# A change to a kernel

A Trainium2 kernel in Tile for eight cores. Each change is traced through the code before it is run; then its result is given, and at the end why.

## The inputs

From the reference program:

~~~python
D_MODEL = 2048
BATCH = 1
SEQ = 256
DEPTH = 1
CHUNK = 64
M_WIDTH = D_MODEL // 2
R_WIDTH = D_MODEL - M_WIDTH
M_HEADS = 4
M_HEAD_DIM = M_WIDTH // M_HEADS
R_BLOCKS = 8
R_BLOCK_DIM = R_WIDTH // R_BLOCKS
CONV_WIDTH = 4
LRU_C = 8.0
N_GROUPS = 4
EXPERTS_PER_GROUP = 8
N_EXPERTS = N_GROUPS * EXPERTS_PER_GROUP
TOP_K = 2
D_EXPERT = D_MODEL // 4
MOE_BLOCK = 128
EPS = 1e-6
IN_SPLITS = [M_WIDTH, M_WIDTH, M_WIDTH, M_WIDTH, M_HEADS, M_HEADS, R_WIDTH, R_WIDTH]
IN_WIDTH = sum(IN_SPLITS)
kernel_name = 'hybrid_mlstm_rglru_hmoe_block'
_first_inputs = setup_float32
_narrow_inputs = setup_float32
~~~

The reference program's inputs, by name, type and shape, before any split over the cores:

~~~text
x: bfloat16 [1, 256, 2048]
c: bfloat16 [1, 2048]
w_ada: bfloat16 [1, 2048, 12288]
b_ada: bfloat16 [1, 12288]
w_in: bfloat16 [1, 2048, 6152]
b_gates: bfloat16 [1, 8]
conv_qk: bfloat16 [1, 4, 2048]
mh_norm_g: bfloat16 [1, 1024]
lru_conv_w: bfloat16 [1, 4, 1024]
lru_conv_b: bfloat16 [1, 1024]
w_lru_a: bfloat16 [1, 8, 128, 128]
b_lru_a: bfloat16 [1, 1024]
w_lru_x: bfloat16 [1, 8, 128, 128]
b_lru_x: bfloat16 [1, 1024]
lru_lambda: bfloat16 [1, 1024]
lru_norm_g: bfloat16 [1, 1024]
w_out: bfloat16 [1, 2048, 2048]
w_group: bfloat16 [1, 2048, 4]
b_group: bfloat16 [1, 4]
w_router: bfloat16 [1, 2048, 32]
b_router: bfloat16 [1, 32]
w_e_gate: bfloat16 [1, 32, 2048, 512]
w_e_up: bfloat16 [1, 32, 2048, 512]
w_e_down: bfloat16 [1, 32, 512, 2048]
final_g: bfloat16 [2048]
~~~

## The kernel

This version passes the check below. Parts that the changes do not touch are left out, as marked.

~~~python
import numpy as np
from contextlib import ExitStack
from concourse import bass, mybir
BF = mybir.dt.bfloat16
F32 = mybir.dt.float32
I32 = mybir.dt.int32
OP = mybir.AluOpType
AF = mybir.ActivationFunctionType
AX = mybir.AxisListType
A4 = ("core_a", "core_b")
A8 = ("core_a", "core_b", "hbm")
ALL = [list(range(8))]
EPS = 1e-6
LN64 = 4.1588830833596715
def input_shard_spec():
    return {
        "mh_norm_g": (None, A4),
        "lru_conv_w": (None, None, A4),
        "lru_conv_b": (None, A4),
        "b_lru_a": (None, A4),
        "b_lru_x": (None, A4),
        "lru_lambda": (None, A4),
# ... lines 23 to 30 left out
def kernel(tc, ins, outs):
    nc = tc.nc
    V, S, G, T, Y = nc.vector, nc.scalar, nc.gpsimd, nc.tensor, nc.sync
# ... lines 34 to 39 left out
    h4 = pid // 2
    par = pid % 2
    with tc.sbuf_pool(name="cst", bufs=1) as cst, tc.sbuf_pool(name="wring", bufs=11) as wring, \
            tc.sbuf_pool(name="big", bufs=3) as big, tc.sbuf_pool(name="sm", bufs=2) as sm, \
            tc.psum_pool(name="pa", bufs=4) as pa, tc.psum_pool(name="pb", bufs=4) as pb:
        def bank(pool=pb):
            return pool.tile([128, 512], F32, name="bank")
        def wtile():
            return wring.tile([128, 4096], BF, name="w")
        def bigt(dt=BF):
            return big.tile([128, 4096], BF, name="bigt")
        ag1 = cst.tile([128, 8, 4], F32, name="ag1")
        agh = cst.tile([128, 8, 38], F32, name="agh")
        yall = cst.tile([128, 8, 2, 256], BF, name="yall")
        x1all = cst.tile([128, 8, 2, 256], BF, name="x1all")
        lgall = cst.tile([128, 8, 2, 37], F32, name="lgall")
        rs = yall
        fin = x1all
        fss = cst.tile([128, 8, 2], F32, name="fss")
        stream = []
        def dep(inst, other, sync=False):
            tc.add_manual_dep(inst.ins, other.ins.name, mybir.DependencyInfo(mybir.DependencyClass.Sync if sync else mybir.DependencyClass.NoSync, mybir.DependencyReason.DATA), reason="order")
        def bulk1(out, in_, **kw):
            d = Y.dma_start(out=out, in_=in_, **kw)
            if len(stream) >= 4:
                dep(d, stream[-4], True)
            stream.append(d)
        def bulk(out, in_, split, **kw):
            for q in range(4):
                if split == 1 and out.shape[1] == 2:
                    o, i = out[:, q // 2, (q % 2) * 1024:(q % 2 + 1) * 1024], in_[:, q // 2, (q % 2) * 1024:(q % 2 + 1) * 1024]
                else:
                    w = out.shape[1] // 4
                    o, i = out[:, q * w:(q + 1) * w], in_[:, q * w:(q + 1) * w]
                bulk1(o, i, **kw)
        def table(name, after):
            p = S.preload_act_table_set(name)
            if after is not None:
                dep(p, after)
            return p
        cT = cst.tile([128, 16], BF, name="cT")
        Y.dma_start(out=cT[:], in_=ins["c"][0].rearrange("(p a) -> p a", a=16))
        prow = cst.tile([14, 256], BF, name="prow")
        cq = ins["conv_qk"][0].rearrange("j (g c) -> j g c", g=2)
        Y.dma_start(out=prow[0:4, :], in_=cq[:, 0, bass.ds(h4 * 256, 256)])
        x_sb = big.tile([128, 2, 2048], BF, name="bigt")
# ... lines 86 to 88 left out
        idf = cst.tile([128, 128], F32, name="idf")
        G.memset(idf[:], 0.0)
        G.affine_select(out=idf[:], in_=idf[:], compare_op=OP.not_equal, fill=1.0, base=0, pattern=[[-1, 128]], channel_multiplier=1)
        brow = cst.tile([6, 256], BF, name="brow")
# ... lines 93 to 98 left out
        wada = {}
        def load_ada(s):
            t = wtile()
            v = t[:].rearrange("p (a c) -> p a c", c=256)
            bulk(v, wav[:, :, s, bass.ds(pid, 1), :].rearrange("p a r c -> p a (r c)"), 8)
            wada[s] = v
        load_ada(1)
        load_ada(0)
        wr = cst.tile([128, 2, 36], BF, name="wr")
        bg = cst.tile([1, 8], BF, name="bg")
        brt = cst.tile([1, 36], BF, name="brt")
        fgb = cst.tile([128, 256], BF, name="fgb")
        wlr = cst.tile([128, 2, 2, 128], BF, name="wlr")
        oh = cst.tile([128, 16], F32, name="oh")
        xsh = cst.tile([128, 2, 256], BF, name="xsh")
        wiv = ins["w_in"][0].rearrange("(a p) c -> p a c", p=128)
        c0 = par * 4104
        def load_in(c, cond=None):
            t = wtile()
            v = t[:].rearrange("p (a c) -> p a c", c=256)
            kw = {} if cond is None else dict(cond=cond)
            bulk(v, wiv[:, :, bass.ds(c, 256)], 8, **kw)
            return v
        evn = par < 1
        wA = load_in(h4 * 256 + c0)
        wB = load_in(h4 * 256 + c0 + 1024)
        wg = cst.tile([128, 16, 8], BF, name="wg")
# ... lines 126 to 130 left out
        wD = load_in(h4 * 256 + 3072, evn)
        wC = load_in(h4 * 256 + 2048, evn)
# ... lines 133 to 158 left out
        idb = cst.tile([128, 128], BF, name="idb")
        V.tensor_copy(idb[:], idf[:])
        onef = cst.tile([128, 128], F32, name="onef")
        V.memset(onef[:], 1.0)
        oneb = cst.tile([128, 256], BF, name="oneb")
        V.memset(oneb[:], 1.0)
        e6 = cst.tile([6, 6, 2], BF, name="e6")
        V.memset(e6[:], 0.0)
        V.tensor_copy(e6[:, :, 0], idf[0:6, 0:6])
        upf = cst.tile([128, 128], F32, name="upf")
        G.affine_select(out=upf[:], in_=onef[:], compare_op=OP.is_ge, fill=0.0, base=0, pattern=[[1, 128]], channel_multiplier=-1)
        sub = cst.tile([128, 128], BF, name="sub")
        G.affine_select(out=sub[:], in_=oneb[:, 0:128], compare_op=OP.is_gt, fill=0.0, base=0, pattern=[[1, 128]], channel_multiplier=-1)
        neg = cst.tile([128, 128], F32, name="neg")
        V.tensor_scalar(neg[:], upf[:], -1e30, 1e30, OP.mult, OP.add)
        iot = cst.tile([128, 256], BF, name="iot")
        G.iota(iot[:], pattern=[[1, 256]], base=1, channel_multiplier=0, allow_small_or_imprecise_dtypes=True)
        epst = cst.tile([128, 3], F32, name="epst")
# ... lines 177 to 179 left out
        eps = epst[:, 0:1]
        def rsq(out, ssum, scale, tb=None):
            i = S.activation(out, ssum, AF.Ln, bias=eps, scale=scale)
            if tb is not None:
                dep(i, tb)
            return S.activation(out, out, AF.Exp, scale=-0.5)
        with tc.collective(replica_groups=ALL, sems=11, shared_outs=[ag1[:], agh[:], yall[:], x1all[:], lgall[:], fss[:]]) as cc:
            ct = sm.tile([128, 16], F32, name="ct")
# ... lines 188 to 191 left out
            cs = sm.tile([128, 16], F32, name="cs")
            V.tensor_tensor(cs[:], ct[:], cT[:], OP.mult)
            chl = cst.tile([128, 16, 2], BF, name="chl")
            V.tensor_copy(chl[:, :, 0], cs[:])
            V.tensor_tensor(chl[:, :, 1], cs[:], chl[:, :, 0], OP.subtract)
            mod = cst.tile([128, 6, 2], F32, name="mod")
            def adaln(segs, after=None):
                p = bank()
                pv = p[:, 0:24].rearrange("p (s i k) -> p s i k", s=6, i=2)
                for s in segs:
                    for i in range(2):
                        m = T.matmul(pv[:, s, i, :], brow[:, i * 128:(i + 1) * 128], e6[:, s, :], start=True, stop=False)
                        if after is not None:
                            dep(m, after)
                        for a in range(16):
                            after_ = T.matmul(pv[:, s, i, :], wada[s][:, a, i * 128:(i + 1) * 128], chl[:, a, :], start=False, stop=(a == 15))
                lo, hi = min(segs), max(segs) + 1
                V.tensor_reduce(mod[:, lo:hi, :].rearrange("p s i -> p (s i)"), pv[:, lo:hi].rearrange("p s i k -> p (s i) k"), AX.X, OP.add)
                return after_
            ss = cst.tile([128, 3], F32, name="ss")
            rst = cst.tile([128, 2], F32, name="rst")
            sq = big.tile([128, 2, 2048], BF, name="bigt")
# ... lines 214 to 219 left out
            for t in range(2):
                V.tensor_scalar(xn[:, t], x_sb[:, t], rst[:, t:t + 1], None, OP.mult)
            xT_t = bigt()
            xT = xT_t[:].rearrange("p (a c) -> p a c", c=256)
            lastT = None
            for g in range(4):
                pt = bank(pa)
                pv = pt[:].bitcast(BF).rearrange("p (a t c) -> p a t c", a=4, t=2)
                for k in range(4):
                    for t in range(2):
                        i = T.transpose(pv[:, k, t, :], xn[:, t, (4 * g + k) * 128:(4 * g + k + 1) * 128], idb[:])
                        if lastT is not None:
                            dep(i, lastT)
                        lastT = i
                if g % 2 == 0:
                    V.tensor_copy(xT_t[:, g * 1024:(g + 1) * 1024], pt[:].bitcast(BF))
                else:
                    S.copy(xT_t[:, g * 1024:(g + 1) * 1024], pt[:].bitcast(BF))
                if g == 0:
                    lastT = adaln([1], lastT)
                if g == 2:
                    lastT = adaln([0], lastT)
            my1 = cst.tile([128, 4], F32, name="my1")
            V.tensor_scalar(my1[:, 0:2], mod[:, 1, :], 1.0, None, OP.add)
            V.tensor_copy(my1[:, 2:4], mod[:, 0, :])
            inc = cc.remote_dma_broadcast_einops(ag1[:], my1[:], remote_sem=cc.sems[0], repeat="R p f -> S p R f")
            warm = bank()
            for _ in range(14):
                i = T.matmul(warm[:, 0:256], idb[:], xT[:, 0], start=True, stop=True)
                dep(i, lastT)
                lastT = i
            mxs = ExitStack()
            mx = mxs.enter_context(tc.sbuf_pool(name="mx", bufs=1, reuse_waits="tile"))
            pc = cst.tile([128, 2, 14], F32, name="pc")
            ptp = bank()
            for i in range(2):
                T.transpose(ptp[:].bitcast(BF)[:, i * 14:(i + 1) * 14], prow[:, i * 128:(i + 1) * 128], idb[0:14, 0:14])
            V.tensor_copy(pc[:].rearrange("p i c -> p (i c)"), ptp[:].bitcast(BF)[:, 0:28])
            dg = mx.tile([128, 2, 2, 4, 128], BF, name="dg")
            for k in range(2):
                for i in range(2):
                    for j in range(4):
                        G.tensor_scalar(dg[:, k, i, j], idb[:], pc[:, i, 4 * k + j:4 * k + j + 1], None, OP.mult)
            ls = cst.tile([128, 2], F32, name="ls")
            lab = sm.tile([128, 2], F32, name="lab")
            V.scalar_tensor_tensor(lab[:], pc[:, :, 12], -1.0, pc[:, :, 12], OP.mult, OP.max)
            S.activation(lab[:], lab[:], AF.Exp, scale=-1.0)
            S.activation(lab[:], lab[:], AF.Ln, bias=onef[:, 0:1])
            V.scalar_tensor_tensor(ls[:], pc[:, :, 12], 0.0, lab[:], OP.min, OP.subtract)
            V.tensor_scalar(ls[:], ls[:], 4.0, None, OP.mult)
            rawA = mx.tile([128, 2, 259], BF, name="rawA")
            rawB = mx.tile([128, 2, 259], BF, name="rawB")
            V.memset(rawA[:, :, 0:3], 0.0)
            V.memset(rawB[:, :, 0:3], 0.0)
            cc.wait_inc(cc.sems[0], inc, acquire=[ag1[:]])
            hnT_t = bigt()
            hnT = hnT_t[:].rearrange("p (a c) -> p a c", c=256)
            for a in range(16):
                r, i = a // 2, a % 2
                if a % 4 != 3:
                    V.tensor_scalar(hnT[:, a], xT[:, a], ag1[:, r, i:i + 1], ag1[:, r, 2 + i:3 + i], OP.mult, OP.add)
                else:
                    S.activation(hnT[:, a], xT[:, a], AF.Identity, bias=ag1[:, r, 2 + i:3 + i], scale=ag1[:, r, i:i + 1])
            def inproj(w, raw, after):
                ps = [bank(pa), bank(pa)]
                for a in range(16):
                    for i in range(2):
                        m = T.matmul(ps[i][:, 0:256], w[:, a, i * 128:(i + 1) * 128], hnT[:, a], start=(a == 0), stop=(a == 15))
                        if after is not None:
                            dep(m, after)
                            after = None
                V.tensor_copy(raw[:, 0, 3:259], ps[0][:, 0:256])
                S.copy(raw[:, 1, 3:259], ps[1][:, 0:256])
                return m
            def conv(k, raw, p):
                for i in range(2):
                    for j in range(4):
                        T.matmul(p[:, i * 256:(i + 1) * 256], dg[:, k, i, j, :], raw[:, i, j:j + 256], start=(j == 0), stop=(j == 3))
            m = inproj(wA, rawA, lastT)
            gp = bank()
            for t in range(2):
                dep(T.matmul(gp[:, t * 8:t * 8 + 8], oneb[0:1, 0:128], bg[0:1, :], start=True, stop=False), m)
                for a in range(16):
                    T.matmul(gp[:, t * 8:t * 8 + 8], hnT[:, a, t * 128:(t + 1) * 128], wg[:, a, :], start=False, stop=(a == 15))
            cvA = bank()
            conv(0, rawA, cvA)
            inproj(wB, rawB, None)
            ysend = cst.tile([128, 2, 256], BF, name="ysend")
            gm = mx.tile([128, 2, 2, 4], F32, name="gm")
            V.tensor_tensor(gm[:].rearrange("p t k c -> p (t k) c"), gp[:, 0:16].rearrange("p (t c) -> p t c", c=4),
                            oh[:, 8:12].unsqueeze(1).broadcast_to([128, 4, 4]), OP.mult)
            gif = mx.tile([128, 2, 2], F32, name="gif")
            V.tensor_reduce(gif[:].rearrange("p t k -> p (t k)"), gm[:].rearrange("p t k c -> p (t k) c"), AX.X, OP.add)
            ig, fg = gif[:, :, 0], gif[:, :, 1]
            lf = mx.tile([128, 2], F32, name="lf")
            ab = mx.tile([128, 2], F32, name="ab")
            V.scalar_tensor_tensor(ab[:], fg, -1.0, fg, OP.mult, OP.max)
            S.activation(ab[:], ab[:], AF.Exp, scale=-1.0)
            S.activation(ab[:], ab[:], AF.Ln, bias=onef[:, 0:1])
            V.scalar_tensor_tensor(lf[:], fg, 0.0, ab[:], OP.min, OP.subtract)
            lfb = mx.tile([128, 2, 128], F32, name="lfb")
            for t in range(2):
                V.tensor_scalar(lfb[:, t], onef[:], lf[:, t:t + 1], None, OP.mult)
            fp = bank()
            T.matmul(fp[:, 0:1], upf[:], lf[:, 0:1], start=True, stop=True)
            T.matmul(fp[:, 1:2], onef[:], lf[:, 0:1], start=True, stop=False)
            T.matmul(fp[:, 1:2], upf[:], lf[:, 1:2], start=False, stop=True)
            T.matmul(fp[:, 256:384], lfb[:, 0], upf[:], start=True, stop=True)
            T.matmul(fp[:, 384:512], lfb[:, 0], onef[:], start=True, stop=False)
            T.matmul(fp[:, 384:512], lfb[:, 1], upf[:], start=False, stop=True)
            ac = mx.tile([128, 2], F32, name="ac")
            V.tensor_tensor(ac[:], ig, fp[:, 0:2], OP.subtract)
            acb = mx.tile([128, 2], F32, name="acb")
            V.tensor_scalar(acb[:], ac[:], -LN64, None, OP.add)
            dgA = mx.tile([128, 2, 128], F32, name="dgA")
            for t in range(2):
                V.tensor_scalar(dgA[:, t], idf[:], ac[:, t:t + 1], None, OP.mult)
            ap = bank()
            for t in range(2):
                T.matmul(ap[:, t * 128:(t + 1) * 128], onef[:], dgA[:, t], start=True, stop=True)
            zer = mx.tile([128, 256], F32, name="zer")
            V.memset(zer[:], 0.0)
            M = mx.tile([128, 256], F32, name="M")
            V.tensor_tensor_scan(M[:], ap[:, 0:256], zer[:], 0.0, OP.max, OP.max)
            X = mx.tile([128, 3, 128], F32, name="X")
# ... lines 345 to 347 left out
            E = mx.tile([128, 3, 128], F32, name="E")
            S.activation(E[:, 0:2], X[:, 0:2], AF.Exp, bias=acb[:, 0:1], scale=-1.0)
            S.activation(E[:, 2], X[:, 2], AF.Exp, bias=acb[:, 1:2], scale=-1.0)
            emb = mx.tile([128, 256], F32, name="emb")
            V.tensor_tensor(emb[:], M[:], fp[:, 256:512], OP.add)
            lastE = S.activation(emb[:], emb[:], AF.Exp, scale=-1.0)
            xr = mx.tile([128, 2, 256], F32, name="xr")
            xrb = mx.tile([128, 2, 256], BF, name="xrb")
            for i in range(2):
                V.tensor_scalar(xr[:, i], cvA[:, i * 256:(i + 1) * 256], pc[:, i, 9:10], None, OP.add)
                S.activation(xrb[:, i], cvA[:, i * 256:(i + 1) * 256], AF.Identity, bias=pc[:, i, 9:10])
            with tc.If(evn) as cnd:
                tb = table("exp_and_others", lastE)
                cvB = bank()
                conv(1, rawB, cvB)
                qk = []
                for k, p in enumerate((cvA, cvB)):
                    th = mx.tile([128, 512], F32, name=f"th{k}")
                    dep(S.activation(th[:], p[:], AF.Tanh, scale=0.5), tb)
                    qt = mx.tile([128, 2, 256], BF, name=f"qk{k}")
                    V.scalar_tensor_tensor(qt[:].rearrange("p i c -> p (i c)"), th[:], 1.0, p[:], OP.add, OP.mult)
                    qk.append(qt)
                op_ = bank()
                og = mx.tile([128, 2, 256], F32, name="og")
                gh = mx.tile([128, 2], F32, name="gh")
                V.tensor_scalar(gh[:], pc[:, :, 8], 0.5, None, OP.mult)
                for i in range(2):
                    for a in range(16):
                        mo = T.matmul(op_[:, i * 256:(i + 1) * 256], wD[:, a, i * 128:(i + 1) * 128], hnT[:, a], start=(a == 0), stop=(a == 15))
                ta = S.activation(og[:].rearrange("p i c -> p (i c)"), op_[:], AF.Tanh, scale=0.5)
                tb = table("natural_log_exp_and_others", ta)
                for i in range(2):
                    V.tensor_scalar(og[:, i], og[:, i], 1.0, gh[:, i:i + 1], OP.add, OP.mult)
                sp = bank()
                for i in range(2):
                    m = T.matmul(sp[:, 0:256], qk[1][:, i, 0:128], qk[0][:, i, :], start=(i == 0), stop=(i == 1))
                    if i == 0:
                        dep(m, mo)
                for i in range(2):
                    m = T.matmul(sp[:, 256:384], qk[1][:, i, 128:256], qk[0][:, i, 128:256], start=(i == 0), stop=(i == 1))
                P = mx.tile([128, 3, 128], BF, name="P")
                V.tensor_tensor(P[:].rearrange("p a c -> p (a c)"), sp[:, 0:384], E[:].rearrange("p a c -> p (a c)"), OP.mult)
                vp = bank(pa)
                dn = bank(pa)
                va = mx.tile([128, 2, 256], BF, name="va")
                for t in range(2):
                    for a in range(16):
                        m_ = T.matmul(vp[:, t * 256:(t + 1) * 256], hnT[:, a, t * 128:(t + 1) * 128], wC[:, a, :], start=(a == 0), stop=(a == 15))
                        if t == 0 and a == 0:
                            dep(m_, m)
                    if t == 0:
                        V.tensor_copy(va[:, 0], vp[:, 0:256])
                        T.matmul(dn[:, 0:128], oneb[:, 0:128], P[:, 0], start=True, stop=True)
                        T.matmul(dn[:, 128:256], oneb[:, 0:128], P[:, 1], start=True, stop=False)
                        T.matmul(dn[:, 128:256], oneb[:, 0:128], P[:, 2], start=False, stop=True)
                den = mx.tile([128, 256], F32, name="den")
                V.scalar_tensor_tensor(den[:], dn[:, 0:256], -1.0, emb[:], OP.mult, OP.max)
                V.tensor_tensor(den[:], dn[:, 0:256], den[:], OP.max)
                V.scalar_tensor_tensor(den[:], den[:], EPS, den[:], OP.mult, OP.mult)
                S.copy(va[:, 1], vp[:, 256:512])
                nT = bank(pa)
                for i in range(2):
                    vi = [va[:, t, i * 128:(i + 1) * 128] for t in range(2)]
                    T.matmul(nT[:, i * 256:i * 256 + 128], vi[0], P[:, 0], start=True, stop=True)
                    T.matmul(nT[:, i * 256 + 128:i * 256 + 256], vi[0], P[:, 1], start=True, stop=False)
                    T.matmul(nT[:, i * 256 + 128:i * 256 + 256], vi[1], P[:, 2], start=False, stop=True)
                nsq = mx.tile([128, 2, 256], BF, name="nsq")
                S.activation(nsq[:].rearrange("p i c -> p (i c)"), nT[:], AF.Square)
                nog = mx.tile([128, 2, 256], F32, name="nog")
                V.tensor_tensor(nog[:].rearrange("p i c -> p (i c)"), nT[:], og[:].rearrange("p i c -> p (i c)"), OP.mult)
                sn = bank(pa)
                for i in range(2):
                    T.matmul(sn[:, 0:256], oneb[:, 0:128], nsq[:, i], start=(i == 0), stop=(i == 1))
                V.scalar_tensor_tensor(den[:], sn[:, 0:256], 1.0 / 256, den[:], OP.mult, OP.add)
                dep(S.activation(den[:], den[:], AF.Ln, bias=epst[:, 2:3]), tb)
                S.activation(den[:], den[:], AF.Exp, scale=-0.5)
                for i in range(2):
                    V.tensor_tensor(ysend[:, i], nog[:, i], den[:], OP.mult)
            with cnd.Else():
                tb = table("exp_and_others", lastE)
                hb = mx.tile([128, 2, 2], F32, name="hb")
                V.tensor_scalar(hb[:], pc[:, :, 10:12], 0.5, None, OP.mult)
                tg = []
                for k in range(2):
                    p = bank()
                    tt = mx.tile([128, 2, 256], F32, name=f"tg{k}")
                    for i in range(2):
                        T.matmul(p[:, i * 256:(i + 1) * 256], wlr[:, k, i, :], xrb[:, i, :], start=True, stop=True)
                        dep(S.activation(tt[:, i], p[:, i * 256:(i + 1) * 256], AF.Tanh, bias=hb[:, i, k:k + 1], scale=0.5), tb)
                    tg.append(tt)
                la = tg[0]
                aa = mx.tile([128, 2, 256], F32, name="og")
# ... lines 440 to 442 left out
                ge = mx.tile([128, 2, 256], F32, name="th0")
                gq = mx.tile([128, 2, 256], F32, name="th1")
                V.scalar_tensor_tensor(gq[:], gr, 0.044715, gr, OP.mult, OP.mult)
                V.scalar_tensor_tensor(gq[:], gq[:], 1.0, gr, OP.add, OP.mult)
                tl_ = mx.tile([128, 2, 256], F32, name="tl")
                t1 = S.activation(tl_[:], la[:], AF.Tanh, scale=0.5)
                t2 = S.activation(ge[:], gq[:], AF.Tanh, scale=0.7978845608028654)
                tb = table("natural_log_exp_and_others", t2)
                dep(tb, t1)
                V.tensor_scalar(tl_[:], tl_[:], -1.0, 1e-18, OP.mult, OP.max)
                dep(S.activation(tl_[:], tl_[:], AF.Ln), tb)
                S.activation(tl_[:], tl_[:], AF.Exp, scale=0.5)
                dep(S.activation(aa[:], la[:], AF.Exp), tb)
                G.tensor_scalar(ge[:], ge[:], 0.5, 0.5, OP.mult, OP.add)
# ... lines 457 to 461 left out
                ysq = mx.tile([128, 2, 256], BF, name="nsq")
                sp = bank()
                rr = mx.tile([128, 2, 256], F32, name="nog")
# ... lines 465 to 478 left out
            sc2 = cst.tile([128, 2], F32, name="sc2")
            V.tensor_scalar(sc2[:], mod[:, 4, :], 1.0, None, OP.add)
            xshT = cst.tile([128, 2, 256], F32, name="xshT")
# ... lines 482 to 486 left out
            wrf = cst.tile([128, 2, 36], F32, name="wrf")
            V.tensor_copy(wrf[:], wr[:])
            b8 = cst.tile([1, 36], F32, name="b8")
            V.tensor_scalar(b8[:], brt[:], 0.125, None, OP.mult)
            wsc = cst.tile([128, 2, 36], F32, name="wsc")
            for i in range(2):
                V.tensor_scalar(wsc[:, i], wrf[:, i], sc2[:, i:i + 1], None, OP.mult)
            payh = cst.tile([128, 38], F32, name="payh")
# ... lines 495 to 497 left out
            for i in range(2):
                shb = lt.tile([128, 128], F32, name="shb")
# ... lines 500 to 504 left out
            x1T = cst.tile([128, 2, 256], F32, name="x1T")
            x1b = cst.tile([128, 2, 256], BF, name="x1b")
            sqT = lt.tile([128, 2, 256], F32, name="sqT", bufs=1)
            xsT = lt.tile([128, 2, 256], BF, name="xsT", bufs=1)
# ... lines 509 to 518 left out
            pay = cst.tile([128, 2, 37], F32, name="pay")
# ... lines 520 to 535 left out
            rot = [0]
            def nxt():
                rot[0] += 1
                return P8[5 + rot[0] % 3]
            cc.wait_inc(cc.sems[2], inch, acquire=[agh[:]])
            lb = lt.tile([128, 36], F32, name="lb", bufs=1)
            V.tensor_reduce(lb[:], agh[:, :, 2:38].rearrange("p r c -> p c r"), AX.X, OP.add)
            cc.wait_inc(cc.sems[4], incl, acquire=[lgall[:]])
            lg = lt.tile([128, 2, 37], F32, name="lg", bufs=1)
            V.tensor_reduce(lg[:].rearrange("p t c -> p (t c)"), lgall[:].rearrange("p r t c -> p (t c) r"), AX.X, OP.add)
            r2 = cst.tile([128, 2], F32, name="r2")
            rsq(r2[:], lg[:, :, 36], 1.0 / 2048)
            L = lt.tile([128, 2, 36], F32, name="L", bufs=1)
            for t in range(2):
                V.scalar_tensor_tensor(L[:, t], lg[:, t, 0:36], r2[:, t:t + 1], lb[:], OP.mult, OP.add)
            gx = lt.tile([128, 2], F32, name="gx", bufs=1)
            V.tensor_reduce(gx[:], L[:, :, 0:4], AX.X, OP.max)
            ge = lt.tile([128, 2, 4], F32, name="gexp", bufs=1)
            V.tensor_tensor(ge[:], L[:, :, 0:4], gx[:].unsqueeze(2).broadcast_to([128, 2, 4]), OP.subtract)
            pen = lt.tile([128, 2, 4], F32, name="pen", bufs=1)
            V.tensor_scalar(pen[:], ge[:], 0.0, -1e30, OP.is_lt, OP.mult)
            S.activation(ge[:], ge[:], AF.Exp)
            Lm = lt.tile([128, 2, 4, 8], F32, name="Lm", bufs=1)
            for t in range(2):
                V.tensor_tensor(Lm[:, t], L[:, t, 4:36].rearrange("p (g e) -> p g e", g=4), pen[:, t].unsqueeze(2).broadcast_to([128, 4, 8]), OP.add)
            m8 = lt.tile([128, 2, 8], F32, name="m8", bufs=1)
            for t in range(2):
                V.max(m8[:, t], Lm[:, t].rearrange("p g e -> p (g e)"))
            sel = lt.tile([128, 2, 32], F32, name="sel", bufs=1)
            ms = lt.tile([128, 2, 4], F32, name="ms", bufs=1)
            msb = lt.tile([128, 2, 4], BF, name="msb", bufs=1)
            tmp = lt.tile([128, 8, 8], F32, name="tmp", bufs=1)
            tmp2 = lt.tile([128, 8, 8], F32, name="tmp2", bufs=1)
# ... lines 569 to 581 left out
            ci = cst.tile([1, 4], I32, name="ci")
            V.tensor_scalar(ci[:], pp[0:1, 8:12], 64.0, None, OP.max)
            ps_ = lt.tile([128, 2, 4], F32, name="ps_", bufs=1)
            V.scalar_tensor_tensor(ps_[:].rearrange("p t g -> p (t g)"), pp[:, 0:8], 1.0, ms[:].rearrange("p t g -> p (t g)"), OP.add, OP.mult)
            Sel = lt.tile([128, 4, 2, 256], BF, name="Sel", bufs=1)
            Wsl = lt.tile([128, 4, 2, 256], BF, name="Wsl", bufs=1)
            def select(j, after=None):
                for t in range(2):
                    i = V.tensor_scalar(Sel[:, j, t], iot[:], ps_[:, t, j:j + 1], r2[:, t:t + 1], OP.is_equal, OP.mult)
                    if after is not None:
                        dep(i, after)
            select(0)
            nm = lt.tile([128, 2], F32, name="nm", bufs=1)
            V.tensor_scalar(nm[:], m8[:, :, 0], -1.0, None, OP.mult)
            Pe = lt.tile([128, 2, 32], F32, name="Pe", bufs=1)
            es = lt.tile([128, 2], F32, name="es", bufs=1)
            gs = lt.tile([128, 2], F32, name="gs", bufs=1)
# ... lines 599 to 605 left out
            ws = lt.tile([128, 2, 4], F32, name="ws", bufs=1)
# ... lines 607 to 611 left out
            acc = lt.tile([128, 2, 2048], BF, name="acc", bufs=1)
            y0s = lt.tile([128, 4, 2048], BF, name="y0s", bufs=1)
            pcs = lt.tile([128, 4, 2, 128], BF, name="pcs", bufs=1)
# ... lines 615 to 620 left out
            def dmm(j, o, l, rr_, **kw):
                if j < 0:
                    T.matmul(o, l, rr_, **kw)
                    return
                rg, mv = regs[j]
                m = T.matmul(o.shape_from_register(rg), l, rr_.shape_from_register(rg), **kw)
                tc.add_manual_dep(m.ins, mv.ins.name, mybir.DependencyInfo(mybir.DependencyClass.NoSync, mybir.DependencyReason.DATA), reason="shape")
            def gather(j):
                xg_t = bigt()
                xg = xg_t[:].rearrange("p (a c) -> p a c", c=256)
# ... lines 631 to 640 left out
                return xg, last
            def slotT(j, st, out):
                pt = nxt()
                for t in range(2):
                    T.transpose(pt[:].bitcast(BF)[:, t * 128:(t + 1) * 128], Wsl[:, j, t, st * 128:(st + 1) * 128], idb[:])
                V.tensor_copy(out.rearrange("p t c -> p (t c)"), pt[:].bitcast(BF)[:, 0:256])
            def combine(js, t, ps, acc_first, stop):
                for c in range(4):
                    p = ps[c]
                    if acc_first:
                        T.matmul(p[:], idb[:], acc[:, t, c * 512:(c + 1) * 512], start=True, stop=False)
                    for q in js:
                        T.matmul(p[:], pcs[:, q, t, :], y0s[:, q, c * 512:(c + 1) * 512], start=(not acc_first and q == js[0]), stop=(stop and q == js[-1]))
            def evict(o, p, c):
                if c % 2:
                    V.tensor_copy(o, p[:])
                else:
                    S.copy(o, p[:])
            def down(j, hh, st, y):
                if j == 3 and st == 0:
                    ps4 = P8[5:8] + P8[0:1]
# ... lines 662 to 680 left out
            for j in range(4):
                slotT(j, 0, pcs[:, j])
                hh = lt.tile([128, 4, 256], BF, name="hh")
                for ht in range(4):
# ... lines 685 to 688 left out
                    si = lt.tile([128, 256], F32, name="si")
# ... lines 690 to 694 left out
                with tc.If(calls[j] > 128):
                    y1 = lt.tile([128, 2048], BF, name="y1", bufs=1)
                    down(j, hh, 1, y1)
                    p1 = lt.tile([128, 2, 128], BF, name="p1", bufs=1)
# ... lines 699 to 725 left out
            x1 = lt.tile([128, 2, 256], F32, name="x1", bufs=1)
            g2b = lt.tile([128, 256], F32, name="g2b", bufs=1)
# ... lines 728 to 733 left out
            for i in range(2):
                dgt = lt.tile([128, 128], F32, name="shb")
# ... lines 736 to 738 left out
            zb = cst.tile([128, 2, 256], BF, name="zb")
            zs = cst.tile([128, 2], F32, name="zs")
            ob = big.tile([128, 2, 2048], BF, name="bigt")
            ov = outs[0][0].rearrange("(t p) c -> p t c", p=128)
            incs = []
            for t in range(2):
# ... lines 745 to 748 left out
                z = lt.tile([128, 256], F32, name="z")
                V.tensor_tensor(z[:], p[:, 0:256], g2b[:], OP.mult)
                V.tensor_tensor(z[:], z[:], x1[:, t], OP.add)
                dmp = lt.tile([128, 256], F32, name="dmp")
# ... lines 753 to 757 left out
            for t in range(2):
                inc, inc2 = incs[t]
                cc.wait_inc(cc.sems[9 + t], inc2, acquire=[fss[:, :, t:t + 1]])
                fs = lt.tile([128, 1], F32, name="fs")
                V.tensor_reduce(fs[:], fss[:, :, t], AX.X, OP.add)
                fr = lt.tile([128, 1], F32, name="fr")
# ... lines 764 to 771 left out
~~~

## The check

Each version is built for the chip and then run in the instruction-level simulator with its race detector on. The run must end, and the outputs must be finite and agree with the reference within bounds. A version can fail by a data race, a semaphore race, a deadlock, NaN or inf, wrong values, a read of memory that it has not written, or a refusal by the build. The simulator fills memory that was never written with NaN and refuses most reads of bytes that still belong to an earlier tile. Tile gives a tile its slot at its first write; tiles of one tag take their slots in the order in which the code first writes them, while other ready work may be reordered; a deadlock over slots is found when the kernel is built.

## Change 1, to the kernel above

~~~diff
--- before.py
+++ after.py
@@ -128,8 +128,8 @@
         G.dma_start(out=bg[:], in_=ins["b_gates"][:])
         Y.dma_start(out=wlr[:, 0], in_=ins["w_lru_a"][0].rearrange("n c d -> c n d"), cond=par > 0)
         Y.dma_start(out=wlr[:, 1], in_=ins["w_lru_x"][0].rearrange("n c d -> c n d"), cond=par > 0)
+        wC = load_in(h4 * 256 + 2048, evn)
         wD = load_in(h4 * 256 + 3072, evn)
-        wC = load_in(h4 * 256 + 2048, evn)
         Y.dma_start(out=xsh[:], in_=xv[:, :, bass.ds(pid * 256, 256)])
         G.dma_start(out=wr[:, :, 0:4], in_=ins["w_group"][0].rearrange("(i p) c -> p i c", p=128))
         G.dma_start(out=wr[:, :, 4:36], in_=ins["w_router"][0].rearrange("(i p) c -> p i c", p=128))
@@ -221,7 +221,7 @@
                 V.tensor_scalar(xn[:, t], x_sb[:, t], rst[:, t:t + 1], None, OP.mult)
             xT_t = bigt()
             xT = xT_t[:].rearrange("p (a c) -> p a c", c=256)
-            lastT = None
+            lastT = adaln([1])
             for g in range(4):
                 pt = bank(pa)
                 pv = pt[:].bitcast(BF).rearrange("p (a t c) -> p a t c", a=4, t=2)
@@ -233,40 +233,36 @@
                         lastT = i
                 if g % 2 == 0:
                     V.tensor_copy(xT_t[:, g * 1024:(g + 1) * 1024], pt[:].bitcast(BF))
+                elif g == 1:
+                    S.copy(xT_t[:, g * 1024:(g + 1) * 1024], pt[:].bitcast(BF))
                 else:
-                    S.copy(xT_t[:, g * 1024:(g + 1) * 1024], pt[:].bitcast(BF))
-                if g == 0:
-                    lastT = adaln([1], lastT)
-                if g == 2:
+                    V.tensor_copy(xT_t[:, 3072:3584], pt[:].bitcast(BF)[:, 0:512])
+                    S.copy(xT_t[:, 3584:4096], pt[:].bitcast(BF)[:, 512:1024])
+                if g == 1:
                     lastT = adaln([0], lastT)
             my1 = cst.tile([128, 4], F32, name="my1")
             V.tensor_scalar(my1[:, 0:2], mod[:, 1, :], 1.0, None, OP.add)
             V.tensor_copy(my1[:, 2:4], mod[:, 0, :])
             inc = cc.remote_dma_broadcast_einops(ag1[:], my1[:], remote_sem=cc.sems[0], repeat="R p f -> S p R f")
-            warm = bank()
-            for _ in range(14):
-                i = T.matmul(warm[:, 0:256], idb[:], xT[:, 0], start=True, stop=True)
-                dep(i, lastT)
-                lastT = i
             mxs = ExitStack()
             mx = mxs.enter_context(tc.sbuf_pool(name="mx", bufs=1, reuse_waits="tile"))
             pc = cst.tile([128, 2, 14], F32, name="pc")
             ptp = bank()
             for i in range(2):
-                T.transpose(ptp[:].bitcast(BF)[:, i * 14:(i + 1) * 14], prow[:, i * 128:(i + 1) * 128], idb[0:14, 0:14])
+                lastP = T.transpose(ptp[:].bitcast(BF)[:, i * 14:(i + 1) * 14], prow[:, i * 128:(i + 1) * 128], idb[0:14, 0:14])
+                dep(lastP, lastT)
+                lastT = lastP
             V.tensor_copy(pc[:].rearrange("p i c -> p (i c)"), ptp[:].bitcast(BF)[:, 0:28])
+            warm = bank()
+            for _ in range(16):
+                i = T.matmul(warm[:, 0:256], idb[:], xT[:, 0], start=True, stop=True)
+                dep(i, lastT)
+                lastT = i
             dg = mx.tile([128, 2, 2, 4, 128], BF, name="dg")
             for k in range(2):
                 for i in range(2):
                     for j in range(4):
                         G.tensor_scalar(dg[:, k, i, j], idb[:], pc[:, i, 4 * k + j:4 * k + j + 1], None, OP.mult)
-            ls = cst.tile([128, 2], F32, name="ls")
-            lab = sm.tile([128, 2], F32, name="lab")
-            V.scalar_tensor_tensor(lab[:], pc[:, :, 12], -1.0, pc[:, :, 12], OP.mult, OP.max)
-            S.activation(lab[:], lab[:], AF.Exp, scale=-1.0)
-            S.activation(lab[:], lab[:], AF.Ln, bias=onef[:, 0:1])
-            V.scalar_tensor_tensor(ls[:], pc[:, :, 12], 0.0, lab[:], OP.min, OP.subtract)
-            V.tensor_scalar(ls[:], ls[:], 4.0, None, OP.mult)
             rawA = mx.tile([128, 2, 259], BF, name="rawA")
             rawB = mx.tile([128, 2, 259], BF, name="rawB")
             V.memset(rawA[:, :, 0:3], 0.0)
@@ -277,10 +273,18 @@
             for a in range(16):
                 r, i = a // 2, a % 2
                 if a % 4 != 3:
-                    V.tensor_scalar(hnT[:, a], xT[:, a], ag1[:, r, i:i + 1], ag1[:, r, 2 + i:3 + i], OP.mult, OP.add)
+                    lasth = V.tensor_scalar(hnT[:, a], xT[:, a], ag1[:, r, i:i + 1], ag1[:, r, 2 + i:3 + i], OP.mult, OP.add)
                 else:
                     S.activation(hnT[:, a], xT[:, a], AF.Identity, bias=ag1[:, r, 2 + i:3 + i], scale=ag1[:, r, i:i + 1])
-            def inproj(w, raw, after):
+            ls = cst.tile([128, 2], F32, name="ls")
+            lab = sm.tile([128, 2], F32, name="lab")
+            lamf = V.scalar_tensor_tensor(lab[:], pc[:, :, 12], -1.0, pc[:, :, 12], OP.mult, OP.max)
+            S.activation(lab[:], lab[:], AF.Exp, scale=-1.0)
+            lastlam = S.activation(lab[:], lab[:], AF.Ln, bias=onef[:, 0:1])
+            V.scalar_tensor_tensor(ls[:], pc[:, :, 12], 0.0, lab[:], OP.min, OP.subtract)
+            V.tensor_scalar(ls[:], ls[:], 4.0, None, OP.mult)
+            dep(lamf, lasth)
+            def inproj(w, raw, after, mid=None):
                 ps = [bank(pa), bank(pa)]
                 for a in range(16):
                     for i in range(2):
@@ -288,6 +292,8 @@
                         if after is not None:
                             dep(m, after)
                             after = None
+                    if a == 9 and mid is not None:
+                        after = mid(m)
                 V.tensor_copy(raw[:, 0, 3:259], ps[0][:, 0:256])
                 S.copy(raw[:, 1, 3:259], ps[1][:, 0:256])
                 return m
@@ -300,10 +306,7 @@
             for t in range(2):
                 dep(T.matmul(gp[:, t * 8:t * 8 + 8], oneb[0:1, 0:128], bg[0:1, :], start=True, stop=False), m)
                 for a in range(16):
-                    T.matmul(gp[:, t * 8:t * 8 + 8], hnT[:, a, t * 128:(t + 1) * 128], wg[:, a, :], start=False, stop=(a == 15))
-            cvA = bank()
-            conv(0, rawA, cvA)
-            inproj(wB, rawB, None)
+                    m = T.matmul(gp[:, t * 8:t * 8 + 8], hnT[:, a, t * 128:(t + 1) * 128], wg[:, a, :], start=False, stop=(a == 15))
             ysend = cst.tile([128, 2, 256], BF, name="ysend")
             gm = mx.tile([128, 2, 2, 4], F32, name="gm")
             V.tensor_tensor(gm[:].rearrange("p t k c -> p (t k) c"), gp[:, 0:16].rearrange("p (t c) -> p t c", c=4),
@@ -315,18 +318,22 @@
             ab = mx.tile([128, 2], F32, name="ab")
             V.scalar_tensor_tensor(ab[:], fg, -1.0, fg, OP.mult, OP.max)
             S.activation(ab[:], ab[:], AF.Exp, scale=-1.0)
-            S.activation(ab[:], ab[:], AF.Ln, bias=onef[:, 0:1])
+            tb = table("exp_and_others", S.activation(ab[:], ab[:], AF.Ln, bias=onef[:, 0:1]))
+            dep(tb, lastlam)
+            tbu = tb
             V.scalar_tensor_tensor(lf[:], fg, 0.0, ab[:], OP.min, OP.subtract)
             lfb = mx.tile([128, 2, 128], F32, name="lfb")
             for t in range(2):
                 V.tensor_scalar(lfb[:, t], onef[:], lf[:, t:t + 1], None, OP.mult)
             fp = bank()
-            T.matmul(fp[:, 0:1], upf[:], lf[:, 0:1], start=True, stop=True)
-            T.matmul(fp[:, 1:2], onef[:], lf[:, 0:1], start=True, stop=False)
-            T.matmul(fp[:, 1:2], upf[:], lf[:, 1:2], start=False, stop=True)
-            T.matmul(fp[:, 256:384], lfb[:, 0], upf[:], start=True, stop=True)
-            T.matmul(fp[:, 384:512], lfb[:, 0], onef[:], start=True, stop=False)
-            T.matmul(fp[:, 384:512], lfb[:, 1], upf[:], start=False, stop=True)
+            def cums(after):
+                dep(T.matmul(fp[:, 0:1], upf[:], lf[:, 0:1], start=True, stop=True), after)
+                T.matmul(fp[:, 1:2], onef[:], lf[:, 0:1], start=True, stop=False)
+                T.matmul(fp[:, 1:2], upf[:], lf[:, 1:2], start=False, stop=True)
+                T.matmul(fp[:, 256:384], lfb[:, 0], upf[:], start=True, stop=True)
+                T.matmul(fp[:, 384:512], lfb[:, 0], onef[:], start=True, stop=False)
+                return T.matmul(fp[:, 384:512], lfb[:, 1], upf[:], start=False, stop=True)
+            m = inproj(wB, rawB, m, cums)
             ac = mx.tile([128, 2], F32, name="ac")
             V.tensor_tensor(ac[:], ig, fp[:, 0:2], OP.subtract)
             acb = mx.tile([128, 2], F32, name="acb")
@@ -336,7 +343,9 @@
                 V.tensor_scalar(dgA[:, t], idf[:], ac[:, t:t + 1], None, OP.mult)
             ap = bank()
             for t in range(2):
-                T.matmul(ap[:, t * 128:(t + 1) * 128], onef[:], dgA[:, t], start=True, stop=True)
+                dep(T.matmul(ap[:, t * 128:(t + 1) * 128], onef[:], dgA[:, t], start=True, stop=True), m)
+            cvA = bank()
+            conv(0, rawA, cvA)
             zer = mx.tile([128, 256], F32, name="zer")
             V.memset(zer[:], 0.0)
             M = mx.tile([128, 256], F32, name="M")
@@ -346,18 +355,12 @@
             V.tensor_copy(X[:, 1], M[:, 128:256])
             V.tensor_tensor(X[:, 2], M[:, 128:256], neg[:], OP.add)
             E = mx.tile([128, 3, 128], F32, name="E")
-            S.activation(E[:, 0:2], X[:, 0:2], AF.Exp, bias=acb[:, 0:1], scale=-1.0)
+            dep(S.activation(E[:, 0:2], X[:, 0:2], AF.Exp, bias=acb[:, 0:1], scale=-1.0), tb)
             S.activation(E[:, 2], X[:, 2], AF.Exp, bias=acb[:, 1:2], scale=-1.0)
             emb = mx.tile([128, 256], F32, name="emb")
             V.tensor_tensor(emb[:], M[:], fp[:, 256:512], OP.add)
             lastE = S.activation(emb[:], emb[:], AF.Exp, scale=-1.0)
-            xr = mx.tile([128, 2, 256], F32, name="xr")
-            xrb = mx.tile([128, 2, 256], BF, name="xrb")
-            for i in range(2):
-                V.tensor_scalar(xr[:, i], cvA[:, i * 256:(i + 1) * 256], pc[:, i, 9:10], None, OP.add)
-                S.activation(xrb[:, i], cvA[:, i * 256:(i + 1) * 256], AF.Identity, bias=pc[:, i, 9:10])
             with tc.If(evn) as cnd:
-                tb = table("exp_and_others", lastE)
                 cvB = bank()
                 conv(1, rawB, cvB)
                 qk = []
@@ -367,73 +370,92 @@
                     qt = mx.tile([128, 2, 256], BF, name=f"qk{k}")
                     V.scalar_tensor_tensor(qt[:].rearrange("p i c -> p (i c)"), th[:], 1.0, p[:], OP.add, OP.mult)
                     qk.append(qt)
-                op_ = bank()
+                vp = bank(pa)
+                va = mx.tile([128, 2, 256], BF, name="va")
+                for t in range(2):
+                    for a in range(16):
+                        m = T.matmul(vp[:, t * 256:(t + 1) * 256], hnT[:, a, t * 128:(t + 1) * 128], wC[:, a, :], start=(a == 0), stop=(a == 15))
+                    if t:
+                        S.copy(va[:, 1], vp[:, 256:512])
+                    else:
+                        V.tensor_copy(va[:, 0], vp[:, 0:256])
+                sp = bank()
+                for i in range(2):
+                    m_ = T.matmul(sp[:, 0:256], qk[1][:, i, 0:128], qk[0][:, i, :], start=(i == 0), stop=(i == 1))
+                    if i == 0:
+                        dep(m_, m)
+                for i in range(2):
+                    m = T.matmul(sp[:, 256:384], qk[1][:, i, 128:256], qk[0][:, i, 128:256], start=(i == 0), stop=(i == 1))
+                P = mx.tile([128, 3, 128], BF, name="P")
+                V.tensor_tensor(P[:].rearrange("p a c -> p (a c)"), sp[:, 0:384], E[:].rearrange("p a c -> p (a c)"), OP.mult)
                 og = mx.tile([128, 2, 256], F32, name="og")
                 gh = mx.tile([128, 2], F32, name="gh")
                 V.tensor_scalar(gh[:], pc[:, :, 8], 0.5, None, OP.mult)
-                for i in range(2):
-                    for a in range(16):
-                        mo = T.matmul(op_[:, i * 256:(i + 1) * 256], wD[:, a, i * 128:(i + 1) * 128], hnT[:, a], start=(a == 0), stop=(a == 15))
-                ta = S.activation(og[:].rearrange("p i c -> p (i c)"), op_[:], AF.Tanh, scale=0.5)
-                tb = table("natural_log_exp_and_others", ta)
-                for i in range(2):
-                    V.tensor_scalar(og[:, i], og[:, i], 1.0, gh[:, i:i + 1], OP.add, OP.mult)
-                sp = bank()
-                for i in range(2):
-                    m = T.matmul(sp[:, 0:256], qk[1][:, i, 0:128], qk[0][:, i, :], start=(i == 0), stop=(i == 1))
-                    if i == 0:
-                        dep(m, mo)
-                for i in range(2):
-                    m = T.matmul(sp[:, 256:384], qk[1][:, i, 128:256], qk[0][:, i, 128:256], start=(i == 0), stop=(i == 1))
-                P = mx.tile([128, 3, 128], BF, name="P")
-                V.tensor_tensor(P[:].rearrange("p a c -> p (a c)"), sp[:, 0:384], E[:].rearrange("p a c -> p (a c)"), OP.mult)
-                vp = bank(pa)
+                def oproj(i, lo, hi, p, after):
+                    for a in range(lo, hi):
+                        m = T.matmul(p[:, 0:256], wD[:, a, i * 128:(i + 1) * 128], hnT[:, a], start=(a == 0), stop=(a == 15))
+                        if after is not None:
+                            dep(m, after)
+                            after = None
+                    return m
+                ops = [bank(pa), bank(pa)]
+                m = oproj(0, 0, 8, ops[0], m)
                 dn = bank(pa)
-                va = mx.tile([128, 2, 256], BF, name="va")
-                for t in range(2):
-                    for a in range(16):
-                        m_ = T.matmul(vp[:, t * 256:(t + 1) * 256], hnT[:, a, t * 128:(t + 1) * 128], wC[:, a, :], start=(a == 0), stop=(a == 15))
-                        if t == 0 and a == 0:
-                            dep(m_, m)
-                    if t == 0:
-                        V.tensor_copy(va[:, 0], vp[:, 0:256])
-                        T.matmul(dn[:, 0:128], oneb[:, 0:128], P[:, 0], start=True, stop=True)
-                        T.matmul(dn[:, 128:256], oneb[:, 0:128], P[:, 1], start=True, stop=False)
-                        T.matmul(dn[:, 128:256], oneb[:, 0:128], P[:, 2], start=False, stop=True)
+                dep(T.matmul(dn[:, 0:128], oneb[:, 0:128], P[:, 0], start=True, stop=True), m)
+                T.matmul(dn[:, 128:256], oneb[:, 0:128], P[:, 1], start=True, stop=False)
+                T.matmul(dn[:, 128:256], oneb[:, 0:128], P[:, 2], start=False, stop=True)
                 den = mx.tile([128, 256], F32, name="den")
-                V.scalar_tensor_tensor(den[:], dn[:, 0:256], -1.0, emb[:], OP.mult, OP.max)
-                V.tensor_tensor(den[:], dn[:, 0:256], den[:], OP.max)
-                V.scalar_tensor_tensor(den[:], den[:], EPS, den[:], OP.mult, OP.mult)
-                S.copy(va[:, 1], vp[:, 256:512])
-                nT = bank(pa)
+                d2 = mx.tile([128, 256], BF, name="d2")
+                nT = bank()
                 for i in range(2):
                     vi = [va[:, t, i * 128:(i + 1) * 128] for t in range(2)]
                     T.matmul(nT[:, i * 256:i * 256 + 128], vi[0], P[:, 0], start=True, stop=True)
                     T.matmul(nT[:, i * 256 + 128:i * 256 + 256], vi[0], P[:, 1], start=True, stop=False)
-                    T.matmul(nT[:, i * 256 + 128:i * 256 + 256], vi[1], P[:, 2], start=False, stop=True)
+                    m = T.matmul(nT[:, i * 256 + 128:i * 256 + 256], vi[1], P[:, 2], start=False, stop=True)
                 nsq = mx.tile([128, 2, 256], BF, name="nsq")
                 S.activation(nsq[:].rearrange("p i c -> p (i c)"), nT[:], AF.Square)
-                nog = mx.tile([128, 2, 256], F32, name="nog")
-                V.tensor_tensor(nog[:].rearrange("p i c -> p (i c)"), nT[:], og[:].rearrange("p i c -> p (i c)"), OP.mult)
-                sn = bank(pa)
-                for i in range(2):
-                    T.matmul(sn[:, 0:256], oneb[:, 0:128], nsq[:, i], start=(i == 0), stop=(i == 1))
-                V.scalar_tensor_tensor(den[:], sn[:, 0:256], 1.0 / 256, den[:], OP.mult, OP.add)
-                dep(S.activation(den[:], den[:], AF.Ln, bias=epst[:, 2:3]), tb)
+                V.scalar_tensor_tensor(den[:], dn[:, 0:256], -1.0, emb[:], OP.mult, OP.max)
+                V.tensor_tensor(den[:], dn[:, 0:256], den[:], OP.max)
+                V.scalar_tensor_tensor(d2[:], den[:], 256 * EPS, den[:], OP.mult, OP.mult)
+                m = oproj(0, 8, 16, ops[0], m)
+                ta = S.activation(og[:, 0], ops[0][:, 0:256], AF.Tanh, scale=0.5)
+                m = oproj(1, 0, 6, ops[1], m)
+                sn = bank()
+                for i in range(2):
+                    m_ = T.matmul(sn[:, 0:256], oneb[:, 0:128], nsq[:, i], start=(i == 0), stop=False)
+                    if i == 0:
+                        dep(m_, m)
+                m = T.matmul(sn[:, 0:256], idb[:], d2[:], start=False, stop=True)
+                ng = mx.tile([128, 2, 256], F32, name="nog")
+                for i in range(2):
+                    V.tensor_scalar(ng[:, i], nT[:, i * 256:(i + 1) * 256], gh[:, i:i + 1], None, OP.mult)
+                oproj(1, 6, 16, ops[1], m)
+                ta = S.activation(og[:, 1], ops[1][:, 0:256], AF.Tanh, scale=0.5)
+                tb = table("natural_log_exp_and_others", ta)
+                dep(S.activation(den[:], sn[:, 0:256], AF.Ln, bias=epst[:, 2:3], scale=1.0 / 256), tb)
                 S.activation(den[:], den[:], AF.Exp, scale=-0.5)
                 for i in range(2):
-                    V.tensor_tensor(ysend[:, i], nog[:, i], den[:], OP.mult)
+                    V.scalar_tensor_tensor(ng[:, i], og[:, i], 1.0, ng[:, i], OP.add, OP.mult)
+                for i in range(2):
+                    V.tensor_tensor(ysend[:, i], ng[:, i], den[:], OP.mult)
             with cnd.Else():
-                tb = table("exp_and_others", lastE)
+                xr = mx.tile([128, 2, 256], F32, name="xr")
+                xrb = mx.tile([128, 2, 256], BF, name="xrb")
+                for i in range(2):
+                    V.tensor_scalar(xr[:, i], cvA[:, i * 256:(i + 1) * 256], pc[:, i, 9:10], None, OP.add)
+                    S.activation(xrb[:, i], cvA[:, i * 256:(i + 1) * 256], AF.Identity, bias=pc[:, i, 9:10])
                 hb = mx.tile([128, 2, 2], F32, name="hb")
                 V.tensor_scalar(hb[:], pc[:, :, 10:12], 0.5, None, OP.mult)
                 tg = []
+                prev = tbu
                 for k in range(2):
                     p = bank()
                     tt = mx.tile([128, 2, 256], F32, name=f"tg{k}")
                     for i in range(2):
                         T.matmul(p[:, i * 256:(i + 1) * 256], wlr[:, k, i, :], xrb[:, i, :], start=True, stop=True)
-                        dep(S.activation(tt[:, i], p[:, i * 256:(i + 1) * 256], AF.Tanh, bias=hb[:, i, k:k + 1], scale=0.5), tb)
+                        ii = S.activation(tt[:, i], p[:, i * 256:(i + 1) * 256], AF.Tanh, bias=hb[:, i, k:k + 1], scale=0.5)
+                        dep(ii, prev)
+                        prev = ii
                     tg.append(tt)
                 la = tg[0]
                 aa = mx.tile([128, 2, 256], F32, name="og")
@@ -446,9 +468,10 @@
                 V.scalar_tensor_tensor(gq[:], gq[:], 1.0, gr, OP.add, OP.mult)
                 tl_ = mx.tile([128, 2, 256], F32, name="tl")
                 t1 = S.activation(tl_[:], la[:], AF.Tanh, scale=0.5)
+                dep(t1, prev)
                 t2 = S.activation(ge[:], gq[:], AF.Tanh, scale=0.7978845608028654)
+                dep(t2, t1)
                 tb = table("natural_log_exp_and_others", t2)
-                dep(tb, t1)
                 V.tensor_scalar(tl_[:], tl_[:], -1.0, 1e-18, OP.mult, OP.max)
                 dep(S.activation(tl_[:], tl_[:], AF.Ln), tb)
                 S.activation(tl_[:], tl_[:], AF.Exp, scale=0.5)
~~~

### Trace

1. The diff, hunk by hunk.
 (a) `wC`/`wD` loads swap places in tag `w` (11 slots) and in `stream`.
 (b) `adaln([1])` moves before the transposes and `adaln([0])` after g == 1. The g == 3 bank is copied half by Vector and half by Scalar. `ptp` precedes `warm`, and `warm` runs 16 times.
 (c) The `ls`/`lab` chain moves after `hnT`, with `dep(lamf, lasth)`.
 (d) `inproj` gains `mid`; `cums` fills `fp` inside `inproj(wB, ...)`; `cvA` is written after `ap`.
 (e) The table load `exp_and_others` moves before the If.
 (f) The If branch is reordered: `vp`, `ops[0]`, `dn`, `ops[1]` in `pa`; `cvB`, `sp`, `nT`, `sn` in `pb`; new `d2`; `nog` is held as `ng`.
 (g) `xr`/`xrb` move into Else, and the Tanh calls there are chained.

2. Weight loads. Both are `load_in(..., evn)`, and both are read only under `tc.If(evn)`. Each `bulk` issues four DMAs, and each waits on the fourth before it in `stream`, which is always an earlier DMA. The names follow the columns: `wC` is still 2048 and is read by `vp`; `wD` is still 3072 and is read by `oproj`. No edge points forward, so the swap closes.

3. Transposes. `lastT = adaln([1])` uses `after=None`; `after_` is its last matmul. At g = 0 the first transpose depends on that. At g = 1 `adaln([0], lastT)` follows the eighth transpose, and g = 2 follows that. `mod[:, 1]` and `mod[:, 0]` are both written before `my1` reads them. For g = 3, `pt` viewed as bf16 has 1024 columns; 0:512 goes to 3072:3584 and 512:1024 to 3584:4096, which covers a = 12 to 15. Could Vector and Scalar read one PSUM bank at once? The Trainium skill says that pairing raises `PSUM_COLLISION`, reads against reads included. Both reads are on one tile, though, and Tile serialises any same-bank pair of two engines within a tensor. Closed.

4. `ptp` and `warm`. `dep(lastP, lastT)` chains two transposes after `adaln([0])` or the g = 3 transposes, then 16 `warm` matmuls. `warm` reads `xT[:, 0]`, written by the g = 0 copy, which depends on nothing later. The `pb` tiles by first write are adaln 1, adaln 0, `ptp`, `warm`: four tiles, four slots. `prow` and `idb` are written earlier.

5. `lab`/`ls`. `lasth` is set at a = 14 (14 % 4 = 2), a Vector instruction, and `lamf` follows it on the same engine. `pc` and `onef` are already written. No `hnT` instruction reads `ls`, so there is no cycle. The printed reader region of `ls` lies later, in Else (lines 440 to 442, unseen); the tile name is unchanged.

6. `inproj(wB, rawB, m, cums)`. `m` is now the last `gp` matmul. The chain is `gp` → `gm` → `gif` → `ab` → `lf` → `lfb` → `cums`, all traced before the call. At a = 9, `mid(m)` takes the i = 1 matmul and `fp`'s first matmul depends on it; the a = 10, i = 0 matmul then depends on the last `fp` matmul. Does the interruption break an accumulation? `ps` are two `pa` banks opened with `start=(a == 0)`; `fp` is a `pb` bank. The `first_mm` flags in `fp` clear only that bank's bits, as the Trainium skill describes the zero region, so a = 10 still adds. Inside `fp`, columns 0:1 close before 1:2 opens, and 256:384 before 384:512, so no two groups are open together.

7. `gp`. The t = 1 bias matmul now depends on the last t = 0 matmul. Its `start` clears bits, not data, and t = 0 is complete. Values hold.

8. `pb` slots onward. First-write order is `gp`, `fp`, `ap`, `cvA`, then `cvB`, `sp`, `nT`, `sn`. `gp` is last read by `gm`, `fp` by `emb`, `ap` by the scan (and possibly unseen lines 345 to 347); the printed reads precede the If. `cvA` is now read in both branches. Suppose that pins its slot until after Else: can the If still place four more tiles in three slots? `cvB`, `sp` and `nT` take three. `cvB`'s last reader is the k = 1 `qt`, and `sp` needs that `qt`, so `cvB` is free before `sn` is first written. Nothing that frees it waits on `sn`. Else places `p`, `p`, then `sp` in three slots, and each `p` is freed by its Tanh. No deadlock.

9. `pa` slots. After `inproj(wB)` both banks are freed by the `raw` copies. The If writes `vp`, `ops[0]`, `dn`, `ops[1]`: four tiles for four slots. Creation order (`ops[1]` before `dn`) differs from write order, but the slot is taken at first write, and with four slots neither waits on the other.

10. The split output projection. `oproj(0, 0, 8)` opens at a = 0; `dn` and `nT` matmuls go to other banks; `oproj(0, 8, 16)` runs with `start=False` and stops at 15. `oproj(1, 0, 6)` and `oproj(1, 6, 16)` are the same in `ops[1]`, with `sn` between. All sixteen terms are summed in each. `og[:, 0]` and `og[:, 1]` are both written before `ng` reads them.

11. Norm arithmetic. Before: Ln of sn/256 + EPS·den² + `epst[:, 2:3]`. Now `d2` is 256·EPS·den², `sn` gains `idb`ᵀ·`d2` = `d2`, and Ln uses `scale=1.0 / 256`: the same sum. `d2` in bf16 costs at most about 0.4 % of that small term. The matmul operands `idb` and `d2` are both bf16 and the group accumulates in fp32 PSUM: `start` at i = 0, `stop` on the last. `den` is rewritten after `d2` reads it, and Tile tracks that.

12. Gate arithmetic. Before: nT·(tanh+1)·gh. Now `ng` = nT·gh, then (og+1)·ng. Equal. `gh` is written before; the in-place operands are SBUF fp32 at partition 0. `nT` is read by Scalar (Square) and Vector (`dn` is a separate tile); the bank's pair is serialised by Tile. Each Vector instruction has one PSUM tensor at most: `dn` with `emb`, `nT` with the scalar `gh`.

13. Tables. `tb` follows Ln of `ab` and, by `dep(tb, lastlam)`, Ln of `lab`, so no natural-log call lands after it. `E`'s first Exp depends on `tb`. In the If, `tb` is rebound only after the Tanh of `og[:, 1]`; Else uses `tbu`, bound outside. The chain `prev` → `t1` → `t2` → `tb` replaces `dep(tb, t1)`. `t1` needs `la` = `tg[0]`, and `gq` comes from `gr`; neither printed input waits on `t1` or `t2`. The Trainium skill adds that the back end puts a load before every activation that needs one, so Square and Identity are covered.

14. Moved names. `xr` and `xrb` are written in Else before `wlr` matmuls read `xrb`; the If never reads them. `cvA`'s two readers in Else are serialised. `mo` and `op_` vanish, with no other printed use. `mx` grows by `d2`, 512 B per partition; the total cannot be formed from the printed lines. Lines 440 to 442, 457 to 461 and 465 to 478 are unseen.

15. Weighing. No fault was met. The riskiest new access is `sn`'s first matmul, the fourth `pb` tile in the If while `cvA` may still be held; it is closed by the `cvB` release at the k = 1 `qt`, before `sp`. Next is `fp` inside the open `ps` groups, closed by separate banks. The version should run to the end with values inside the bounds; the remaining doubt is unseen lines and the space total.

Verdict before the run: it passes the check (chance of passing: 86 in 100).

### Result

The version passed the check.

## Why change 1 passed

A near version deadlocked:

~~~text
concourse.bass_interp.DeadlockException: Deadlock detected!
Tile w_242 (needed by I-243, InstDMACopy from kernel.py::63) is waiting for a slot of tag 'w' (without tag= or offset=, a tile's tag is its name) of pool 'wring' (bufs=11); all of that tag's slots are held by w_181, w_186, w_196, w_201, w_206, w_211, w_216, w_222, w_227, w_232, w_237.
If the tiles on a line above must be live at the same time, raise bufs= for their tag or give some of them another tag.
Core 0, ins I-244, InstDMACopy from kernel.py::63 deadlocked waiting for instruction I-243, InstDMACopy from kernel.py::63 to start in instruction I-244
[cut]
~~~

From that version to this one:

~~~diff
--- before.py
+++ after.py
@@ -321,4 +321,5 @@
             tb = table("exp_and_others", S.activation(ab[:], ab[:], AF.Ln, bias=onef[:, 0:1]))
             dep(tb, lastlam)
+            tbu = tb
             V.scalar_tensor_tensor(lf[:], fg, 0.0, ab[:], OP.min, OP.subtract)
             lfb = mx.tile([128, 2, 128], F32, name="lfb")
@@ -447,5 +448,5 @@
                 V.tensor_scalar(hb[:], pc[:, :, 10:12], 0.5, None, OP.mult)
                 tg = []
-                prev = tb
+                prev = tbu
                 for k in range(2):
                     p = bank()
~~~

The weak place is the name `tb`, which is bound before the branch and again inside it. The If arm runs `tb = table("natural_log_exp_and_others", ta)`. Python traces both arms in turn, so a later `tb` in Else means that load, which belongs to the other arm. `tbu = tb`, taken outside the branch, keeps the earlier `exp_and_others` load, and `prev = tbu` gives Else's first Tanh an edge to an instruction that precedes both arms.

The near version differs only there: it has `prev = tb`. Its first `dep(ii, prev)` therefore ties a Tanh in Else to a table load in the If arm. The instructions of both arms are scheduled together as a discrete unit, not interleaved with outside work, and the edge crosses between two alternatives inside it. That rule comes from the code and from how Tile treats If blocks.

The message shows only the consequence: `w_242`, needed by I-243, waits for tag `w`, whose 11 slots are all held, and I-244 waits on I-243. Likely the branch could not be completed, so weight tiles read in it or after it were not released, and the ring stalled. The printed part of the message names neither the Tanh nor the table load; the two differing hunks lead to them through `tb` and `prev`. The deadlock was found at the build, so nothing reached a chip.

The trace in hindsight. The forecast was right. Step 13 decided it: "Else uses `tbu`, bound outside", though it did not say what a `tb` rebound in the If arm would have cost. Step 15 ranked the `sn` matmul as the riskiest access; the near run shows the risk sat in the edge of step 13. The counts hold: four `pb` tiles by first write in the If (`cvB`, `sp`, `nT`, `sn`), four `pa` tiles (`vp`, `ops[0]`, `dn`, `ops[1]`), 512 B for `d2`. The result settles the `mx` space doubt and, for the simulator, the values after the rewritten norm. The left-out Else lines and the lines before the If were set aside in steps 8, 13 and 14, not guessed.

To carry over. When a change adds a manual dependency in an Else arm through a Python name, check whether the If arm rebinds that name, since both arms are traced in turn and the edge may then reach into the other arm.
